# A change to a kernel

A Trainium2 kernel in raw Bass. Each change is traced through the code before it is run; then its result is given, and at the end why.

## The inputs

From the reference program:

~~~python
D_MODEL = 2048
BATCH = 1
SEQ = 256
DEPTH = 2
BRANCH_W = D_MODEL // 2
N_BRANCH = 4
CHUNK = 64
EPS = 1e-6
GDN_HEADS = 8
GDN_DK = BRANCH_W // GDN_HEADS
GDN_CONV = 4
GDN_QKV = 3 * BRANCH_W
HGRN_HEADS = 8
HGRN_DK = BRANCH_W // HGRN_HEADS
S5_GROUP = 16
S5_GROUPS = BRANCH_W // S5_GROUP
S5_STATE = 64
RET_HEADS = 8
RET_DK = BRANCH_W // RET_HEADS
ROPE_BASE = 10000.0
MAX_START = 4096
GATE_COLS = N_BRANCH * D_MODEL
SPLIT_SIZES = (GDN_QKV, GDN_HEADS, GDN_HEADS, BRANCH_W,
               BRANCH_W, BRANCH_W, BRANCH_W, BRANCH_W,
               BRANCH_W, BRANCH_W,
               BRANCH_W, BRANCH_W, BRANCH_W, BRANCH_W,
               GATE_COLS)
N_IN = sum(SPLIT_SIZES)
kernel_name = 'hybrid_gdn_hgrn2_s5_retention_gated_merge'
~~~

The reference program's inputs, by name, type and shape:

~~~text
x: float32 [1, 256, 2048]
positions: int32 [1, 256]
norm_w: float32 [2, 2048]
w_in: float32 [2, 2048, 22544]
gdn_conv_w: float32 [2, 3072, 4]
gdn_a_log: float32 [2, 8]
gdn_dt_bias: float32 [2, 8]
gdn_norm_w: float32 [2, 128]
hgrn_lb_logits: float32 [2, 1024]
hgrn_norm_w: float32 [2, 128]
s5_lambda_re: float32 [2, 64, 64]
s5_lambda_im: float32 [2, 64, 64]
s5_log_dt: float32 [2, 64]
s5_b_re: float32 [2, 64, 64, 16]
s5_b_im: float32 [2, 64, 64, 16]
s5_c_re: float32 [2, 64, 16, 64]
s5_c_im: float32 [2, 64, 16, 64]
s5_d: float32 [2, 1024]
s5_glu_w: float32 [2, 1024, 1024]
s5_glu_b: float32 [2, 1024]
w_branch: float32 [2, 4, 1024, 2048]
w_out: float32 [2, 2048, 2048]
final_norm_w: float32 [2048]
~~~

## The kernel

This version passes the check below. Parts that the changes do not touch are left out, as marked.

~~~python
import math
from contextlib import ExitStack
import numpy as np
import concourse.bass as bass
from concourse import mybir
P = 128
D_MODEL, SEQ, DEPTH = 2048, 256, 2
BRANCH_W = D_MODEL // 2
UNITS = BRANCH_W // P
KT = D_MODEL // P
KB = BRANCH_W // P
EPS = 1e-6
# ... lines 13 to 16 left out
ST = 4
# ... lines 18 to 32 left out
NB = len(BLOCKS) + 2
# ... lines 34 to 76 left out
GA_N, GB_N, HA_N, RA_N, SA_N = 20, 3, 11, 3, 4
# ... lines 78 to 115 left out
def trunk_kernel(nc, A, out):
# ... lines 117 to 120 left out
    with ctx:
# ... lines 122 to 149 left out
        ident, upto, neg_upto, after, mask_dt, mask_ds = (sq[:, a, :] for a in range(6))
# ... lines 151 to 157 left out
        ones = sb("ones", [P, P])
# ... lines 159 to 194 left out
        gnorm = sb("gnorm", [P, 4])
# ... lines 196 to 200 left out
        gk2, gq2 = (tt[:, 2 * n:2 * n + 2, :].rearrange("p a n -> p (a n)") for n in range(2))
# ... lines 202 to 205 left out
        vt = in_work(P)
# ... lines 207 to 254 left out
        GB, RA = bank("GB"), bank("RA")
        S4 = ctx.enter_context(nc.psum_tensor("S4", [P, ST, 512], f32))
        SA, SB, HA, GA = (S4[:, j, :] for j in range(ST))
        x_banks = (GA, HA, SA, SB, RA, PJ[1])
        gate_banks = ((SB, HA), (PJ[0], PJ[1]))
        branch_banks = ((GA, GB), (SA, RA))
        turn_banks = (SB, HA, GA, GB)
# ... lines 262 to 287 left out
        ga_w, ga_r = sem("ga_written"), sem("ga_read")
        gb_w, gb_r = sem("gb_written"), sem("gb_read")
        ha_w, ha_r = sem("ha_written"), sem("ha_read")
        ra_w, ra_r = sem("ra_written"), sem("ra_read")
        sa_w, sa_r = sem("sa_written"), sem("sa_read")
        spread_ready, dec_raised, dec_masked = sem("spread_ready"), sem("dec_raised"), sem("dec_masked")
        dec_logs, dec_s_ready = sem("dec_logs"), sem("dec_s_ready")
        conv_staged, conv_summed, conv_done = sem("conv_staged"), sem("conv_summed"), sem("conv_done")
# ... lines 296 to 321 left out
        def _(sp):
            sp.dma_start(x_tok[:, 1, :], XV[:, 1, :]).then_inc(x_in, 16)
            sp.dma_start(sq[:, :, :], A["c_squares"]).then_inc(squares_in, 16)
            for l in range(DEPTH):
# ... lines 326 to 330 left out
                def load_joint(i, base, u):
# ... lines 332 to 334 left out
                    for t, off in enumerate(JOINT):
# ... lines 336 to 383 left out
        def _(pool):
            pool.sem_inc(pj_read, 2)
            pool.sem_inc(split_used, RING)
            for s in raw_used + [ga_r, gb_r, ha_r, ra_r, sa_r, gdn_qkv_used, hgrn_used, ret_used, s5_used,
                                 bc_used, params_used]:
                pool.sem_inc(s, 1)
            def add_raw(i, n):
# ... lines 391 to 393 left out
                pool.dma_start(w_lo[i % RING][:, OWN:, :], raw_w[i % RING][:, OWN:, :], accum_op=ALU.add).then_inc(
                    low_landed, 16)
            def s5_matrices(n):
# ... lines 397 to 399 left out
                for a, name in enumerate(("s5_b_re", "s5_b_im")):
# ... lines 401 to 403 left out
                for a, name in enumerate(("s5_c_re", "s5_c_im")):
# ... lines 405 to 410 left out
                for a, (b, m) in enumerate(((0, 0), (1, 1), (0, 1), (1, 0))):
# ... lines 412 to 419 left out
                for g in range(2):
# ... lines 421 to 423 left out
                    nc.gpsimd.tensor_tensor(bview[rows_g, 1, :, g, :], b_t[rows_g, 2], b_t[rows_g, 3],
                                            ALU.add)
                pool.drain().then_inc(bc_padded, 1)
            for l in range(DEPTH):
# ... lines 428 to 454 left out
                for u in range(UNITS):
# ... lines 456 to 471 left out
                    nc.gpsimd.tensor_tensor(gnorm[:, :], gnorm[:, :], mhalf[:, 0:4], ALU.pow).then_inc(
# ... lines 473 to 482 left out
                    def inverse_root(ms):
                        nc.gpsimd.tensor_tensor(ms[:, 2:4], ms[:, 0:2], eps_p[:, :], ALU.add)
# ... lines 485 to 501 left out
        def _(act):
            A_ = nc.scalar.activation
            act.dma_start(x_tok[:, 0, :], XV[:, 0, :]).then_inc(x_in, 16)
            for n, name in enumerate(("s5_lambda_re", "s5_lambda_im")):
                act.dma_start(lam[:, n, :], A[name].rearrange("l (j g) p -> (l j) (g p)", g=2)).then_inc(s5_in, 16)
            act.dma_start(log_dt[:, :], A["s5_log_dt"].rearrange("l (j g) -> (l j) g", g=2)).then_inc(s5_in, 16)
            def square_x(c, a):
                return A_(gate_s[:, a, :], x_tok[:, a, c * WIDE:(c + 1) * WIDE], ACT.Square,
                          accum_out=x_sq[:, c, a:a + 1])
# ... lines 511 to 524 left out
            for l in range(DEPTH):
# ... lines 526 to 582 left out
                def delta_finish(v):
                    act.wait_ge(ga_w, (l * UNITS + v + 1) * GA_N)
                    A_(yT[:, 0, v, :], GA[:, 0:SEQ], ACT.Copy, scale=vec[:, V_GNW:V_GNW + 1]).then_inc(ga_r, 1)
                def spread_gates(v):
                    for a in range(2):
                        A_(g_wide[:, a, :], ones[:, :], ACT.Copy, scale=gate_g[:, a, ds(v, 1)])
                    act.drain().then_inc(spread_ready, 1)
                for u in range(UNITS):
# ... lines 591 to 593 left out
                    ga0, gb0 = n * GA_N, n * GB_N
                    ha0, sa0, cv0 = n * HA_N, n * SA_N, n * 3
# ... lines 596 to 609 left out
                        part = (1, 0, 2)[m]
                        return conv_w[:, ds(u + part * UNITS, 1), k:k + 1].rearrange("p a b -> p (a b)")
                    def silu_conv(m, square=None):
                        act.wait_ge(conv_summed, cv0 + (m + 1))
                        t = (gk, gq, gv)[m]
                        last = A_(t, t, ACT.Silu)
                        if square is not None:
                            act.drain()
                            last = A_(square, t, ACT.Square)
                        last.then_inc(conv_done, 1)
                    def square_sums(src, ms, scale):
                        for a in range(2):
                            last = A_(junk[:, a, :], src[:, a * P:(a + 1) * P], ACT.Square,
                                      scale=scale[a], accum_out=ms[:, a:a + 1])
                        return last
                    def gate_of(branch):
                        return yT[:, branch, ds(u, 1), :].rearrange("p a n -> p (a n)")
                    def copy_r(s):
                        act.wait_ge(ga_w, ga0 + (4 + 2 * (s - 1)))
                        A_(blocks_of(rr[:, 1, :], 1 << s), in_turn(tt[:, 0, :], tt[:, 1, :], 1 << s), ACT.Copy)
                        A_(rr[:, 0, :], GA[:, 0:P], ACT.Copy).then_inc(ga_r, 1)
                    def stage_joint(a):
                        if a == 0:
                            act.wait_ge(ret_used, n1)
                            act.wait_ge(joint_half, n1)
                        else:
                            act.wait_ge(split_used, s0 + (JOINT0 + JOINTS + RING))
                        A_(hrv[:, a, :, :], PJ[a][:, 0:2 * P].rearrange("p (t n) -> p t n", t=2), ACT.Copy)
                        A_(yT[:, 0:2, u, a * P:(a + 1) * P], PJ[a][:, 2 * P:4 * P].rearrange("p (t n) -> p t n", t=2),
                           ACT.Silu).then_inc(pj_read, 1)
                    def finish(branch, bank_, weight):
                        return A_(gate_of(branch), bank_[:, 0:SEQ], ACT.Copy, scale=vec[:, weight:weight + 1])
                    def stage_rope(m, b):
                        src = projected(b)
                        A_(rx[m][:, :], src, ACT.Copy)
                        A_(rsw[m][0:64, :], src[64:128, :], ACT.Copy)
                        A_(rsw[m][64:128, :], src[0:64, :], ACT.Copy).then_inc(pj_read, 1)
                        act.drain().then_inc(rope_staged, 1)
                    def stage_bc():
                        act.wait_ge(sa_w, sa0 + 1)
                        A_(bc_T[:, :, :], SA, ACT.Copy).then_inc(sa_r, 1)
                    def stage_u():
                        act.wait_ge(s5_used, n1)
                        A_(s_u[:, :], projected(B_SU), ACT.Copy).then_inc(pj_read, 1)
                        act.drain().then_inc(u_staged, 1)
                    ahead(0)
                    if u == 0:
                        stage_u()
                        ahead(1)
                        gate_logits()
                        if l:
                            stage_bc()
                        ahead(2)
                        gate_exps()
# ... lines 664 to 670 stand in the diff
                        stage_conv(B_GQ, 1)
                        act.drain().then_inc(conv_staged, 1)
                        ahead(5)
                        decays()
                        if n == 0:
                            stage_bc()
                        ahead(6)
                        silu_conv(1, gq2)
                        if n == 0:
                            act.wait_ge(s5_par_ready, 1)
                            phases(0)
                    else:
                        stage_bc()
                        delta_finish(u - 1)
                        stage_u()
                        ahead(1)
                        decays()
                        ahead(2)
# ... lines 689 to 695 stand in the diff
                        ahead(5)
                        silu_conv(1, gq2)
                        ahead(6)
                    A_(hsig[:, 0, :], projected(B_HF), ACT.Tanh, scale=0.5).then_inc(pj_read, 1)
                    act.drain()
                    if u == 0:
                        act.wait_ge(bounds_ready, l1)
                    act.wait_ge(hgrn_used, n1)
                    A_(hf[:, :], hsig[:, 0, :], ACT.Identity, scale=lb[:, u, 0:1], bias=lb[:, u, 1:2])
                    A_(hk[:, :], hsig[:, 0, :], ACT.Identity, scale=lb[:, u, 2:3], bias=lb[:, u, 0:1])
                    act.drain().then_inc(hf_hk_ready, 1)
                    ahead(7)
                    if n == 0:
                        sines(0)
                        cosines()
                    ahead(8)
                    if n == 0:
                        rope_sines()
                    A_(hq[:, :], projected(B_HQ), ACT.Silu).then_inc(pj_read, 1)
                    act.drain().then_inc(hq_staged, 1)
                    ahead(9)
                    copy_r(1)
                    ahead(10)
                    stage_conv(B_GV, 2)
                    act.drain().then_inc(conv_staged, 1)
                    ahead(11)
                    copy_r(2)
                    ahead(12)
                    ahead(13)
                    copy_r(3)
                    ahead(14)
                    ahead(15)
                    copy_r(4)
                    ahead(16)
                    ahead(17)
                    copy_r(5)
                    silu_conv(2)
                    ahead(18)
                    stage_joint(0)
                    stage_joint(1)
                    act.drain().then_inc(joint_staged, 1)
                    act.wait_ge(ha_w, ha0 + 9)
                    A_(h_att[:, 2, :], HA[:, 0:P], ACT.Copy)
                    A_(h_att1, HA[:, P:2 * P], ACT.Copy)
                    act.drain().then_inc(ha_r, 1)
                    act.wait_ge(gb_w, gb0 + 3)
                    for a in range(2):
                        A_(vb[:, a, :], GB[:, a * P:(a + 1) * P], ACT.Copy, scale=gfac[:, a:a + 1])
                    act.drain().then_inc(gb_r, 1)
                    ahead(19)
                    copy_r(6)
                    if u + 1 < UNITS:
                        spread_gates(u + 1)
                    ahead(20)
# ... lines 750 to 763 left out
                    act.wait_ge(ga_w, ga0 + 19)
                    square_sums(GA, g_ms, (gfac[:, 6:7], gfac[:, 7:8]))
# ... lines 766 to 874 left out
        def _(dve):
            TS, TT, STT = nc.vector.tensor_scalar, nc.vector.tensor_tensor, nc.vector.scalar_tensor_tensor
# ... lines 877 to 881 left out
            nc.vector.memset(ones[:, :], 1.0)
            nc.vector.memset(s5_par[:, :, STATE_ROWS:], 0.0)
            nc.vector.memset(mhalf[:, :], -0.5)
            nc.vector.memset(eps_p[:, :], EPS * P)
            nc.vector.memset(w_abp[:, 2 * KT * 2 * UNITS:].bitcast(f32), 0.0)
            def reduce_turns(dst, angle, n_buf):
                TS(n_buf, angle, 1.0 / TWO_PI, MAGIC, ALU.mult, ALU.add)
                dve.drain()
                TS(n_buf, n_buf, MAGIC, None, ALU.subtract)
                dve.drain()
                for c in (C1, C2, C3):
                    STT(angle, n_buf, -c, angle, ALU.mult, ALU.add)
                    dve.drain()
                TS(dst, angle, 1.0 / TWO_PI, 0.5, ALU.mult, ALU.min)
                dve.drain()
                return TS(dst, dst, -0.5, None, ALU.max)
# ... lines 898 to 907 left out
            def square_x(c, a, squares):
                xv = x_tok[:, a, c * WIDE:(c + 1) * WIDE]
                return STT(squares, xv, 1.0, xv, ALU.mult, ALU.mult, accum_out=x_sq[:, c, a:a + 1])
            def mean_part(n):
                dve.wait_ge(sq_ready, 2 * n - 1)
                TT(x_part[:, :], x_sq[:, 0, :], x_sq[:, 1, :], ALU.add)
                dve.drain()
                TT(x_part[:, :], x_part[:, :], x_sq[:, 2, :], ALU.add)
                dve.drain()
                TS(x_part[:, :], x_part[:, :], 1.0 / D_MODEL, EPS, ALU.mult, ALU.add)
                dve.drain()
            def mean_square(n):
                dve.wait_ge(sq_ready, 2 * n)
                STT(x_rs[:, :], x_sq[:, CHUNKS - 1, :], 1.0 / D_MODEL, x_part[:, :], ALU.mult, ALU.add).then_inc(
                    ms_ready, 1)
            def rope_angles():
# ... lines 924 to 927 left out
                TS(rope_at, rope_at, ccols[:, 0:1], None, ALU.mult)
                dve.drain()
                reduce_turns(rms, rope_at, rope_n).then_inc(rope_ready, 1)
            def rope_factors():
                dve.wait_ge(rope_done, 1)
                TS(rope_cos[:, :], rope_cos[:, :], -1.0, 1.0, ALU.mult, ALU.add)
                TS(rope_sin[:, :], rope_sin[:, :], ccols[:, 1:2], None, ALU.mult)
                dve.drain()
            def s5_growth():
                dve.wait_ge(s5_act, 2)
                TS(L(2), L(2), 0.5, None, ALU.min)
                TT(L(5), L(4), L(4), ALU.mult)
                TS(L(6), L(0), 0.5, None, ALU.is_gt)
                TS(L(7), s5_rows[:, 0, :], -1.0, None, ALU.add)
# ... lines 942 to 944 left out
                TS(L(8), L(2), -1.0, 1.0, ALU.mult, ALU.add)
                TS(L(5), L(5), -2.0, None, ALU.mult)
                TT(L(10), L(10), L(11), ALU.add)
# ... lines 948 to 951 left out
                STT(L(8), L(2), 2.0, L(8), ALU.mult, ALU.mult)
# ... lines 953 to 957 left out
                TT(L(8), L(8), L(7), ALU.add)
                TS(L(9), L(5), 1.0, None, ALU.add)
# ... lines 960 to 966 left out
            def s5_ratio():
                TT(L(8), L(8), L(9), ALU.mult)
                dve.drain()
                TT(L(8), L(8), L(5), ALU.add)
# ... lines 971 to 976 left out
                TT(L(5), L(5), L(6), ALU.add)
# ... lines 978 to 982 left out
            def s5_params():
                dve.wait_ge(s5_rowsT, 1)
                CP(s5_par[:, :, 0:STATE_ROWS], GB[:, P:P + 4 * STATE_ROWS].rearrange("p (a n) -> p a n", a=4))
                dve.drain().then_inc(s5_par_ready, 1)
            def diagonal(n):
                dve.wait_ge(rms_ready, n)
                for a in range(2):
                    TS(am[:, a, :], ident, x_rs[:, a:a + 1], None, ALU.mult)
# ... lines 991 to 995 left out
            for l in range(DEPTH):
# ... lines 997 to 1001 left out
                CP(vec[:, :], GB[:, 0:V_ROWS]).then_inc(vec_ready, 1)
# ... lines 1003 to 1008 left out
                def s5_phases(n):
                    dve.wait_ge(phase_rounded, n + 1)
                    STT(s5_re, s5_im, MAGIC, s5_re, ALU.subtract, ALU.subtract).then_inc(phase_ready, 1)
                for i in range(KT // 2):
                    dve.wait_ge(h_hi_ready, l * (KT // 2) + i + 1)
                    for j in range(2):
                        k = 2 * i + j
                        last = STT(h_lo[:, k, :], x_banks[i % XBANKS][:, j * SEQ:(j + 1) * SEQ],
# ... lines 1017 to 1027 left out
                def gate_sums():
# ... lines 1029 to 1036 left out
                    TT(gate_t[:, 1], ab[:, :, UNITS:2 * UNITS],
                       dt_bias[:, :].unsqueeze(1).to_broadcast([P, 2, UNITS]), ALU.add)
                    dve.drain()
                    TS(gate_t[:, 3], gate_t[:, 1], 0.0, None, ALU.max)
                    STT(gate_t[:, 2], gate_t[:, 1], -1.0, gate_t[:, 1], ALU.mult, ALU.max)
                    dve.drain().then_inc(dve_p, 1)
                def gate_steps():
                    dve.wait_ge(act_p, l1)
                    TS(gate_t[:, 0], gate_t[:, 0], 1.0, None, ALU.add)
                    TT(gate_t[:, 3], gate_t[:, 3], gate_t[:, 2], ALU.add)
# ... lines 1047 to 1049 left out
                    STT(gate_g[:, :, :], gate_t[:, 3], -1.0, a_log[:, :].unsqueeze(1).to_broadcast([P, 2, UNITS]),
                        ALU.mult, ALU.mult).then_inc(g_ready, 1)
                def bounds():
                    if l == 0:
                        dve.wait_ge(consts_in, 16 * 5)
                    TT(lb_t[:, 2, :], lb_t[:, 0, :], lb_t[:, 1, :], ALU.add)
# ... lines 1056 to 1061 left out
                    STT(lb_t[:, 1, :], lb_t[:, 1, :], lsel[:, ds(l, 1)], lb_t[:, 0, :], ALU.mult, ALU.add)
# ... lines 1063 to 1065 left out
                    TS(lb[:, :, 0], lb_t[:, 2, :], -0.5, 0.5, ALU.mult, ALU.add)
                    TS(lb[:, :, 1], lb_t[:, 2, :], 0.5, 0.5, ALU.mult, ALU.add)
                    TS(lb[:, :, 2], lb_t[:, 2, :], 0.5, -0.5, ALU.mult, ALU.add)
                    dve.drain().then_inc(bounds_ready, 1)
                def gate_columns():
                    dve.wait_ge(gc_written, l1)
                    G16 = RA[:, 0:2 * UNITS].rearrange("p (a u) -> p u a", a=2)
                    TS(unit_cols[:, :, C_GC0:C_GC1 + 1], G16, 1.0, None, ALU.mult)
                    TS(unit_cols[:, :, C_NGC0:C_NGC1 + 1:2], G16, -1.0, None, ALU.mult)
                    TS(unit_cols[:, :, C_SUF0], RA[:, 2 * UNITS:3 * UNITS], 1.0, None, ALU.mult)
                    dve.drain().then_inc(cols_ready, 1)
                def ret_variance(v):
# ... lines 1078 to 1084 left out
                    TS(r_rs[:, :], r_mv[:, :, 1], EPS, None, ALU.add)
                    dve.drain().then_inc(r_var_ready, 1)
                def ret_normalize(v):
                    dve.wait_ge(r_rs_ready, l * UNITS + v + 1)
                    for a in range(2):
                        TS(r_o[:, a, :], RA[:, a * P:(a + 1) * P], r_mv[:, a, 0:1], r_rs[:, a:a + 1],
# ... lines 1091 to 1097 left out
                for u in range(UNITS):
                    n = l * UNITS + u
                    n1 = n + 1
                    ga0, gb0, ha0 = n * GA_N, n * GB_N, n * HA_N
                    ra0, sa0, cv0 = n * RA_N, n * SA_N, n * 3
                    def gated_heads(o, bank_, rs, branch):
                        for a in range(2):
                            STT(o[:, a, :], bank_[:, a * P:(a + 1) * P], rs[:, 2 + a:3 + a],
# ... lines 1106 to 1109 left out
                    def conv_taps(m):
                        dve.wait_ge(conv_staged, cv0 + (m + 1))
                        t = (gk, gq, gv)[m]
                        for k in range(CONV - 2, -1, -1):
                            last = STT(t, conv_in[m][:, k:k + SEQ], tap(m, k), t, ALU.mult, ALU.add)
# ... lines 1115 to 1123 left out
                    def invert(s):
                        if s + 1 < LEVELS:
                            level_mask(s + 1)
                        dve.wait_ge(ga_w, ga0 + (5 + 2 * (s - 1)))
                        if s + 1 < LEVELS:
                            for m in range(2):
                                t = in_turn(tt[:, 2 * m, :], tt[:, 2 * m + 1, :], 1 << s)
                                TT(t, t, blocks_of(GA[:, m * P:(m + 1) * P], 1 << s), ALU.subtract)
                        else:
                            t = tt[:, 1:4:2, P // 2:P]
                            TT(t, t, GA[:, 0:P].rearrange("p (a n) -> p a n", a=2), ALU.subtract)
                        dve.drain().then_inc(ga_r, 1)
                    def s5_turn(half):
# ... lines 1137 to 1139 left out
                        dve.wait_ge(sa_w, sa0 + (2 + half))
# ... lines 1141 to 1143 left out
                        TT(s5_q[:, 2:4], re, s5_sin[:, j], ALU.mult).then_inc(sa_r, 1)
                        dve.drain()
                    def s5_add(half):
                        j = slice(2 * half, 2 * half + 2)
                        TT(s5_re[:, j], s5_p[:, 0:2], s5_q[:, 0:2], ALU.add)
                        TT(s5_im[:, j], s5_p[:, 2:4], s5_q[:, 2:4], ALU.subtract)
                        dve.drain()
                    def s5_scan(half):
                        for j in range(2 * half, 2 * half + 2):
                            mag = s5_par[:, 0, ds(l * STATE_TILES + u * ST + j, 1)].to_broadcast([P, SEQ])
                            for v in (s5_re, s5_im):
                                nc.vector.tensor_tensor_scan(v[:, j, :], mag, v[:, j, :], 0.0, ALU.mult, ALU.add)
                    def s5_back(step):
                        dve.drain()
                        a, b, c, op = ((s5_p, s5_re, s5_cos, ALU.mult), (s5_q, s5_im, s5_sin, ALU.mult),
                                       (s5_p, s5_p, s5_q, ALU.subtract), (s5_re, s5_re, s5_sin, ALU.mult),
                                       (s5_im, s5_im, s5_cos, ALU.mult), (s5_q, s5_im, s5_re, ALU.add))[step]
# ... lines 1161 to 1189 left out
                    def rope(m):
# ... lines 1191 to 1194 left out
                        last = TT(rx[m][:, :], rx[m][:, :], rsw[m], ALU.add)
                        return last
                    def decay_logs():
                        dve.wait_ge(gb_w, gb0 + 1)
                        for a in range(2):
                            row, at = GB[:, a * P:(a + 1) * P], unit_cols[:, u, C_GC0 + a:C_GC0 + a + 1]
                            TS(dec_t[:, 2 * a, :], row, at, 0.0, ALU.subtract, ALU.min)
                            TS(dec_s[:, a, :], row, at, 0.0, ALU.subtract, ALU.max)
                        TS(dec_t[:, 1, :], GB[:, P:2 * P], unit_cols[:, u, C_SUF0:C_SUF0 + 1], None, ALU.add).then_inc(
                            gb_r, 1)
                        dve.drain().then_inc(dec_logs, 1)
                    if u == 0:
                        ahead(0)
                        if n == 0:
                            s5_ratio()
                        ahead(1)
                        gate_sums()
                        if n:
                            dve.wait_ge(sincos_ready, n1)
                            s5_turn(0)
                        gate_steps()
                        if n:
                            s5_add(0)
                        else:
                            s5_params()
                        ahead(2)
                        gate_columns()
                        conv_taps(0)
                        ahead(3)
                        if n:
                            s5_turn(1)
                        ahead(4)
                        conv_taps(1)
                        ahead(5)
                        if n:
                            s5_add(1)
                        decay_logs()
                        bounds()
                        ahead(6)
                        if n == 0:
                            rope_angles()
                            s5_phases(0)
                    else:
                        ahead(0)
                        decay_logs()
                        ahead(1)
                        ret_variance(u - 1)
                        dve.wait_ge(sincos_ready, n1)
                        s5_turn(0)
                        ret_normalize(u - 1)
                        ahead(2)
                        s5_add(0)
                        conv_taps(0)
                        ahead(3)
                        ahead(4)
                        s5_turn(1)
                        conv_taps(1)
# ... lines 1252 to 1259 stand in the diff
                    dve.wait_ge(gnorm_ready, n1)
                    TT(gfac[:, 0:2], gnorm[:, 0:2], unit_cols[:, u, C_BETA0:C_BETA1 + 1], ALU.mult)
                    TS(gfac[:, 6:8], gnorm[:, 2:4], DK_SCALE, None, ALU.mult)
                    dve.drain()
                    TT(gfac[:, 2:4], gfac[:, 0:2], gnorm[:, 0:2], ALU.mult)
                    dve.drain()
                    TS(gfac[:, 4:6], gfac[:, 2:4], -1.0, None, ALU.mult)
                    dve.wait_ge(ga_w, ga0 + 1)
                    dve.wait_ge(dec_s_ready, n1)
                    for a in range(2):
                        STT(am[:, a, :], GA[:, a * P:(a + 1) * P], gfac[:, 2 + a:3 + a], dec_s[:, a, :],
                            ALU.mult, ALU.mult)
                    TT(kx[:, :], GA[:, 2 * P:3 * P], dec_t[:, 1, :], ALU.mult).then_inc(ga_r, 1)
                    dve.drain()
                    TT(xm[0][:, :, :], am[:, :, :], lower[:, 0, :].unsqueeze(1).to_broadcast([P, 2, P]), ALU.mult)
                    ahead(7)
                    dve.wait_ge(ga_w, ga0 + 2)
                    dve.wait_ge(dec_masked, n1)
                    TT(g_att[:, :, :].rearrange("p a n -> p (a n)"), GA[:, 0:3 * P],
                       dec_t[:, :, :].rearrange("p a n -> p (a n)"), ALU.mult)
                    dve.drain().then_inc(ga_r, 1)
                    ahead(8)
                    TT(tt[:, 0:4:2, :], ident.unsqueeze(1).to_broadcast([P, 2, P]), xm[0][:, :, :], ALU.subtract)
                    dve.wait_ge(ga_w, ga0 + 3)
                    CP(am[:, 1, :], GA[:, 2 * P:3 * P])
                    STT(tt[:, 1:4:2, :], GA[:, 0:2 * P].rearrange("p (a n) -> p a n", a=2), -1.0,
                        ident.unsqueeze(1).to_broadcast([P, 2, P]), ALU.mult, ALU.add)
                    dve.drain()
                    level_mask(1)
                    dve.drain().then_inc(ga_r, 1)
                    if u:
                        s5_scan(0)
                        ahead(9)
                        s5_scan(1)
                        invert(1)
                        dve.wait_ge(hq_staged, n1)
                        h_scores(0)
                        ahead(10)
                        h_scores(1)
                        ahead(11)
                        invert(2)
                        h_scores(2)
                        ahead(12)
                        h_scores(3)
                        ahead(13)
                    else:
                        if n == 0:
                            dve.wait_ge(sincos_ready, n1)
                            s5_turn(0)
                            ahead(9)
                            s5_add(0)
                        else:
                            ahead(9)
                        ahead(10)
# ... lines 1314 to 1355 left out
                    dve.wait_ge(ga_w, ga0 + 16)
                    CP(vn[:, 0, :], GA[:, 0:P])
# ... lines 1358 to 1360 left out
                    dve.wait_ge(ga_w, ga0 + 17)
                    STT(vt[:, :], GA[:, 0:P], gfac[:, 5:6], vb[:, 1, :], ALU.mult, ALU.add)
# ... lines 1363 to 1369 left out
                    dve.wait_ge(ga_w, ga0 + 18)
                    CP(vn[:, 1, :], GA[:, 0:P])
# ... lines 1372 to 1377 left out
                    dve.wait_ge(sa_w, sa0 + 4)
                    STT(yT[:, 2, ds(u, 1), :].rearrange("p a n -> p (a n)"), s_u[:, :],
                        vec[:, ds(u + V_S5D, 1)], SA[:, 0:SEQ], ALU.mult, ALU.add).then_inc(sa_r, 1)
# ... lines 1381 to 1388 left out
                    gated_heads(g_o, GA, g_ms, 0)
# ... lines 1390 to 1402 left out
                def mix_branch(q):
# ... lines 1404 to 1409 left out
                    if m:
                        dve.drain()
                        TT(mv, mv, gate_s, ALU.add)
# ... lines 1413 to 1417 left out
                def residual(c):
                    if c == CHUNKS - 1:
                        dve.wait_ge(x_half, l1)
                        xv = x_tok[:, 0, c * WIDE:(c + 1) * WIDE]
                        TT(xv, xv, out_banks[c % 2][0][:, :], ALU.add).then_inc(x_summed, 1)
                        dve.wait_ge(split_used, p0 + (OUT_SLOT0 + (c + 1) * GATE_SLOTS + RING))
                        xv = x_tok[:, 1, c * WIDE:(c + 1) * WIDE]
                        TT(xv, xv, out_banks[c % 2][1][:, :], ALU.add).then_inc(x_summed, 1)
# ... lines 1426 to 1430 left out
                    for a in range(2):
                        xv = x_tok[:, a, c * WIDE:(c + 1) * WIDE]
                        TT(xv, xv, out_banks[c % 2][a][:, :], ALU.add).then_inc(x_summed, 1)
# ... lines 1434 to 1493 left out
            for a in range(2):
                last = TS(x_tok[:, a, n], x_tok[:, a, n], x_rs[:, a:a + 1], None, ALU.mult)
            last.then_inc(final_ready, 1)
            n = slice((CHUNKS - 1) * WIDE, CHUNKS * WIDE)
            for a in range(2):
                last = STT(x_tok[:, a, n], x_tok[:, a, n], x_rs[:, a:a + 1], final_w[:, n], ALU.mult, ALU.mult)
            last.then_inc(final_ready, 1)
        @block.tensor
        def _(pe):
            def MM(o, w, m, start=True, stop=True):
                return nc.tensor.matmul(o, w, m, start=start, stop=stop)
# ... lines 1505 to 1511 left out
            for l in range(DEPTH):
# ... lines 1513 to 1515 left out
                MM(GB[:, 0:V_ROWS], vec_rows[:, :], ident[0:V_ROWS, 0:V_ROWS]).then_inc(vec_rowsT, 1)
# ... lines 1517 to 1529 left out
                def s5_rows_turn():
                    pe.wait_ge(s5_rows_ready, 1)
                    for a in range(4):
                        last = MM(GB[:, P + a * STATE_ROWS:P + (a + 1) * STATE_ROWS], s5_rows[:, a, :],
                                  ident[0:STATE_ROWS, 0:STATE_ROWS])
# ... lines 1535 to 1543 left out
                def ab_turn():
                    pe.wait_ge(ab_staged, l1)
                    for a in range(2):
                        last = MM(RA[:, SEQ + a * AB:SEQ + (a + 1) * AB], abT[:, a * P:(a + 1) * P], ident[0:AB, 0:AB])
                    last.then_inc(ab_written, 1)
                def gate_sums():
                    pe.wait_ge(g_ready, l1)
                    MM(RA[:, 0:2 * UNITS], upto, gate_g[:, :, :].rearrange("p a u -> p (a u)"))
                    MM(RA[:, 2 * UNITS:3 * UNITS], after, gate_g[:, 0, :]).then_inc(gc_written, 1)
                for u in range(UNITS):
                    n = l * UNITS + u
                    n1 = n + 1
                    pj0, ga0, gb0, ha0 = n * NB, n * GA_N, n * GB_N, n * HA_N
                    ra0, sa0, cv0 = n * RA_N, n * SA_N, n * 3
                    r0 = rl + u * USES
                    def project(i):
                        b, h = i // 2 if i < JOINT0 else (i - JOINTS) // 2, i % 2
                        o = PJ[b % 2]
                        if h == 0:
                            pe.wait_ge(pj_read, pj0 + (block_read(b) + 1))
                        def is_split(j):
                            pe.wait_ge(raw_used[j % RING], r0 + (j // RING + 2))
                        is_split(i)
                        for k in range(HALF):
                            if i in DMA_LOW and k == OWN:
                                pe.wait_ge(low_landed, 16 * lows_made(n, i))
                            if u == 0 and b == 0 and k % 2 == 0:
                                pe.wait_ge(h_ready, x0 + (h * HALF + k) // 2 + 1)
                            last = three_pass(o[:, 0:SEQ], lambda k: (w_hi[i % RING][:, k, :], w_lo[i % RING][:, k, :]),
                                              k, lambda k: (h_hi[:, h * HALF + k, :], h_lo[:, h * HALF + k, :]),
                                              h == 0 and k == 0, h == 1 and k == HALF - 1)
                        last.then_inc(split_used, 1)
                    def project_joint(i):
                        pe.wait_ge(raw_used[i % RING], r0 + (i // RING + 2))
                        w = [t[i % RING][:, :, :].rearrange("p k n -> p (k n)") for t in (w_hi, w_lo)]
                        order = [(a, j) for a in range(2) for j in range(2)]
                        if i in DMA_LOW:
                            order = [(a, j) for j in range(2) for a in range(2)]
                        for a, j in order:
                            if i == JOINT0 and j == 0:
                                pe.wait_ge(pj_read, pj0 + (JOINT0 // 2 + a + 1))
                            if i in DMA_LOW and (a, j) == (0, 1):
                                pe.wait_ge(low_landed, 16 * lows_made(n, i))
                            k = 2 * (i - JOINT0) + j
                            wh, wl = (t[:, j * WIDE:(j + 1) * WIDE] for t in w)
                            mh, ml = (t[:, k, a * P:(a + 1) * P] for t in (h_hi, h_lo))
                            MM(PJ[a][:, :], mh, wh, k == 0, False)
                            MM(PJ[a][:, :], mh, wl, False, False)
                            last = MM(PJ[a][:, :], ml, wh, False, k == KT - 1)
                            if a == 0 and k == KT - 1:
                                last.then_inc(joint_half, 1)
                        last.then_inc(split_used, 1)
                    def gdn_bank(stage):
                        pe.wait_ge(ga_r, ga0 + (stage + 1))
                    def g_rows():
                        pe.wait_ge(spread_ready, n1)
                        pe.wait_ge(gb_r, gb0 + 1)
                        for a in range(2):
                            last = MM(GB[:, a * P:(a + 1) * P], g_wide[:, a, :], upto)
                        last.then_inc(gb_w, 1)
# ... lines 1604 to 1614 stand in the diff
                        for a in range(2):
                            MM(GA[:, a * P:(a + 1) * P], gk[:, a * P:(a + 1) * P], gk[:, a * P:(a + 1) * P])
                        MM(GA[:, 2 * P:3 * P], gk[:, 0:P], gk[:, P:2 * P]).then_inc(ga_w, 1)
                    def g_values():
                        pe.wait_ge(conv_done, cv0 + 3)
                        pe.wait_ge(gb_r, gb0 + 3)
                        for a in range(2):
                            last = TR(GB[:, a * P:(a + 1) * P], gv[:, a * P:(a + 1) * P], ident)
                        last.then_inc(gb_w, 1)
                    def g_gram_q():
                        gdn_bank(1)
                        MM(GA[:, 0:2 * P], gk[:, 0:P], gq)
                        MM(GA[:, 2 * P:3 * P], gk[:, P:2 * P], gq[:, P:2 * P]).then_inc(ga_w, 1)
                    def g_first():
                        gdn_bank(2)
                        TR(GA[:, 0:P], xm[0][:, 1, :], ident)
                        TR(GA[:, P:2 * P], xm[0][:, 0, :], ident)
                        TR(GA[:, 2 * P:3 * P], am[:, 1, :], ident).then_inc(ga_w, 1)
                    def g_tx(s):
                        gdn_bank(3 + 2 * (s - 1))
                        MM(blocks_of(GA[:, 0:P], 1 << s), xm[s % 2][:, 0, :],
                           in_turn(tt[:, 2, :], tt[:, 3, :], 1 << s)).then_inc(ga_w, 1)
                    def g_txt(s):
                        gdn_bank(4 + 2 * (s - 1))
                        if s + 1 < LEVELS:
                            MM(GA[:, 0:P], rr[:, 0, :], rr[:, 1, :])
                            MM(GA[:, P:2 * P], rr[:, 1, :], rr[:, 0, :]).then_inc(ga_w, 1)
                        else:
                            MM(GA[:, 0:P // 2], rr[:, 0, :], rr[:, 1, P // 2:P])
                            MM(GA[:, P // 2:P], rr[:, 1, :], rr[:, 0, P // 2:P]).then_inc(ga_w, 1)
                    def g_new0():
                        gdn_bank(15)
                        MM(GA[:, 0:P], tt[:, 3, :], vb[:, 0, :]).then_inc(ga_w, 1)
                    def g_cross():
                        gdn_bank(16)
                        MM(GA[:, 0:P], kx[:, :], vn[:, 0, :]).then_inc(ga_w, 1)
                    def g_new1():
                        gdn_bank(17)
                        MM(GA[:, 0:P], tt[:, 1, :], vt[:, :]).then_inc(ga_w, 1)
                    def attend(o, att, val):
                        MM(o[:, 0:P], att[0], val[:, 0, :])
                        MM(o[:, P:2 * P], att[1], val[:, 0, :], True, False)
                        return MM(o[:, P:2 * P], att[2], val[:, 1, :], False, True)
                    def to_channels(o, src, used):
                        TR(o[:, 0:P], src[:, 0, :], ident).then_inc(used, 1)
                        return TR(o[:, P:2 * P], src[:, 1, :], ident)
                    def g_out():
                        gdn_bank(18)
                        attend(GA, [g_att[:, m, :] for m in range(3)], vn).then_inc(ga_w, 1)
                    def g_turn(v):
                        pe.wait_ge(ga_r, (l * UNITS + v + 1) * GA_N)
                        to_channels(GA, g_o, gdn_qkv_used).then_inc(ga_w, 1)
                    def s_turn():
                        pe.wait_ge(bc_padded, n1)
                        pe.wait_ge(sa_r, sa0 + 1)
                        for a in range(4):
                            last = TR(SA[:, a * P:(a + 1) * P], bc_pad[:, a, :], ident)
                        last.then_inc(sa_w, 1)
                    def s_bu(half):
                        pe.wait_ge(u_staged, n1)
                        pe.wait_ge(sa_r, sa0 + (2 + half))
# ... lines 1676 to 1683 left out
                    def s_bu_all():
                        pe.wait_ge(u_staged, n1)
                        pe.wait_ge(sa_r, sa0 + 2)
                        pe.wait_ge(ha_r, ha0 + 1)
                        pe.wait_ge(ga_r, ga0 + 1)
# ... lines 1689 to 1696 left out
                    def s_cx():
                        pe.wait_ge(x_re_im_ready, n1)
                        pe.wait_ge(sa_r, sa0 + 4)
# ... lines 1700 to 1702 left out
                            last = MM(SA[rows_, 0:SEQ], bc_T[:, 3, rows_], s5_q[:, j, :], False, True)
                        last.then_inc(sa_w, 1)
                    def h_pairs(stage):
                        if stage == 0:
                            pe.wait_ge(hq_staged, n1)
                            pe.wait_ge(hf_hk_ready, n1)
                        pe.wait_ge(ha_r, ha0 + (stage + 1))
                        if stage == 0:
                            MM(HA[:, 0:P], hk[:, P:2 * P], hq[:, P:2 * P])
                            MM(HA[:, P:2 * P], hk[:, 0:P], hq[:, 0:P]).then_inc(ha_w, 1)
                        else:
                            s = 1 << (stage - 1)
                            MM(HA[:, 0:P].rearrange("p (a b s) -> p a b s", a=2, s=s),
                               h_w, halves_of(hk[:, P:2 * P], hq[:, s:P], s)).then_inc(ha_w, 1)
                    def h_cross():
                        pe.wait_ge(ha_r, ha0 + 9)
                        MM(HA[:, 0:P], hk[:, 0:P], hq[:, P:2 * P])
                        TR(HA[:, P:2 * P], h_att[:, 0, :], ident).then_inc(ha_w, 1)
                    def h_out():
                        pe.wait_ge(joint_staged, n1)
                        pe.wait_ge(ha_r, ha0 + 10)
                        attend(HA, (h_att[:, 1, :], h_att[:, 2, :], h_att1), hv).then_inc(ha_w, 1)
                    def h_turn():
                        pe.wait_ge(ha_r, ha0 + 11)
                        to_channels(HA, h_o, hgrn_used).then_inc(ha_w, 1)
                    def r_scores():
                        pe.wait_ge(roped, n1)
                        pe.wait_ge(ra_r, ra0 + 1)
                        MM(RA[:, 0:2 * P], rx[1][:, 0:P], rx[0][:, :])
                        MM(RA[:, 2 * P:3 * P], rx[1][:, P:2 * P], rx[0][:, P:2 * P]).then_inc(ra_w, 1)
                    def r_out(v):
                        pe.wait_ge(joint_staged, l * UNITS + v + 1)
                        pe.wait_ge(ra_r, (l * UNITS + v) * RA_N + 2)
                        attend(RA, [r_att[:, m, :] for m in range(3)], rv).then_inc(ra_w, 1)
                    def r_turn(v):
                        pe.wait_ge(ra_r, (l * UNITS + v + 1) * RA_N)
                        to_channels(RA, r_o, ret_used).then_inc(ra_w, 1)
                    if u == 0:
                        project(0)
                        project(1)
                        ab_project()
                        if l:
                            s_turn()
                        project(2)
                        ab_turn()
                        if l:
                            s_bu_all()
                        project(3)
                        if l == 0:
                            s5_rows_turn()
                        project(4)
                        gate_sums()
                        project(5)
                        g_rows()
# ... lines 1757 to 1762 stand in the diff
                    else:
                        project(0)
                        s_turn()
                        g_turn(u - 1)
                        g_rows()
                        project(1)
                        r_out(u - 1)
                        project(2)
                        s_bu_all()
                        project(3)
                        r_turn(u - 1)
# ... lines 1774 to 1782 stand in the diff
                    g_first()
                    project(10)
                    g_tx(1)
                    if n == 0:
                        s_bu(1)
                    project(11)
                    g_txt(1)
                    h_pairs(0)
                    project_joint(12)
                    g_tx(2)
                    h_pairs(1)
                    project_joint(13)
                    g_txt(2)
                    h_pairs(2)
                    project_joint(14)
                    g_tx(3)
                    h_pairs(3)
                    project_joint(15)
                    g_txt(3)
                    h_pairs(4)
                    project_joint(16)
                    g_tx(4)
                    h_pairs(5)
                    project_joint(17)
                    g_txt(4)
                    h_pairs(6)
                    project_joint(18)
                    g_tx(5)
                    h_pairs(7)
                    project_joint(19)
                    g_txt(5)
                    h_cross()
                    g_values()
                    project(20)
                    g_tx(6)
                    project(21)
                    g_txt(6)
                    h_out()
                    project(22)
                    g_new0()
                    project(23)
                    g_cross()
                    project(24)
                    g_new1()
                    h_turn()
                    project(25)
                    g_out()
                    r_scores()
                    s_cx()
                    project(26)
                    project(27)
                p0, pr, q0 = sl + POST_SPLIT0, rl + UNITS * USES, l * STEPS
                def slot_ready(i):
# ... lines 1836 to 1862 left out
                def branch(q, i):
                    hi, lo = y_parts(MERGE_ORDER[q % N_BRANCH])
                    if i == 0:
# ... lines 1866 to 1868 left out
                        if q == 1:
                            pe.wait_ge(sa_r, l1 * UNITS * SA_N + 1)
                            pe.wait_ge(ra_r, l1 * UNITS * RA_N + 1)
                    wide(branch_slot(q) + i, branch_banks[q % 2], 2 * i, hi, lo, i == 0, i == BRANCH_SLOTS - 1)
                def turn(i):
# ... lines 1874 to 1876 left out
                    for j in range(2):
                        for a in range(2):
                            last = TR(turn_banks[i % 4][:, j * SEQ + a * P:j * SEQ + (a + 1) * P],
                                      merged[:, a, (2 * i + j) * P:(2 * i + j + 1) * P], ident)
# ... lines 1881 to 1895 left out
                pe.wait_ge(gb_r, l1 * UNITS * GB_N + 1)
# ... lines 1897 to 1943 left out
~~~

## The check

Each version is built for the chip and then run in the instruction-level simulator with its race detector on. The run must end, and the outputs must be finite and agree with the reference within bounds. A version can fail by a data race, a semaphore race, a deadlock, NaN or inf, wrong values, a read of memory that it has not written, or a refusal by the build. The simulator fills memory that was never written with NaN and refuses most reads of bytes that still belong to an earlier tile.

## Change 1, to the kernel above

~~~diff
--- before.py
+++ after.py
@@ -664,7 +664,7 @@
                         stage_conv(B_GK, 0)
                         act.drain().then_inc(conv_staged, 1)
                         ahead(3)
-                        silu_conv(0, gk2)
+                        silu_conv(0)
                         act.wait_ge(g_ready, l1)
                         spread_gates(0)
                         ahead(4)
@@ -689,7 +689,7 @@
                         stage_conv(B_GK, 0)
                         act.drain().then_inc(conv_staged, 1)
                         ahead(3)
-                        silu_conv(0, gk2)
+                        silu_conv(0)
                         ahead(4)
                         stage_conv(B_GQ, 1)
                         act.drain().then_inc(conv_staged, 1)
@@ -1252,8 +1252,14 @@
                         ret_finish(u - 1)
                         ahead(5)
                         s5_add(1)
+                    dve.wait_ge(ga_w, ga0 + 1)
+                    for a in range(2):
+                        STT(vt[:, :], GA[:, a * P:(a + 1) * P], 1.0, ident, ALU.mult, ALU.mult,
+                            accum_out=gnorm[:, a:a + 1])
+                        dve.drain()
+                    TS(gnorm[:, 0:2], gnorm[:, 0:2], EPS, None, ALU.add)
                     dve.wait_ge(gb_w, gb0 + 2)
-                    TS(gnorm[:, :], GB[:, 0:4], EPS, None, ALU.add).then_inc(gb_r, 1)
+                    TS(gnorm[:, 2:4], GB[:, 0:2], EPS, None, ALU.add).then_inc(gb_r, 1)
                     dve.drain().then_inc(gsum_ready, 1)
                     if u:
                         ahead(6)
@@ -1604,11 +1610,11 @@
                     def g_norms():
                         pe.wait_ge(conv_done, cv0 + 2)
                         pe.wait_ge(gb_r, gb0 + 2)
-                        for m, t in enumerate((gk2, gq2)):
-                            for a in range(2):
-                                last = MM(GB[:, 2 * m + a:2 * m + a + 1], t[:, a * P:(a + 1) * P], ones[:, 0:1])
+                        for a in range(2):
+                            last = MM(GB[:, a:a + 1], gq2[:, a * P:(a + 1) * P], ones[:, 0:1])
                         last.then_inc(gb_w, 1)
                     def g_gram_k():
+                        pe.wait_ge(conv_done, cv0 + 1)
                         gdn_bank(0)
                         if n:
                             pe.wait_ge(sa_r, sa0 + 3)
@@ -1757,6 +1763,7 @@
                         if l == 0:
                             s_turn()
                         project(6)
+                        g_gram_k()
                         if l == 0:
                             s_bu(0)
                         project(7)
@@ -1774,9 +1781,9 @@
                         project(4)
                         project(5)
                         project(6)
+                        g_gram_k()
                         project(7)
                     g_norms()
-                    g_gram_k()
                     project(8)
                     g_gram_q()
                     project(9)
~~~

### Trace

1. The hunks, in order.
 - ACT, `u == 0`: `silu_conv(0, gk2)` becomes `silu_conv(0)`. The square into gk2 (`tt[:, 0:2]`) goes, and conv_done is raised by the Silu itself.
 - ACT, `u > 0`: the same.
 - DVE: a wait on `ga_w >= ga0 + 1`, two STTs from GA and `ident` into vt with `accum_out` into `gnorm[:, 0:2]`, and a TS adding EPS. The GB read shrinks to `GB[:, 0:2]`, written to `gnorm[:, 2:4]`.
 - PE `g_norms`: only two matmuls, from gq2, into `GB[:, 0:2]`.
 - PE `g_gram_k`: a new wait on `conv_done >= cv0 + 1`.
 - PE order: `g_gram_k()` moves from after `g_norms()` to after `project(6)`, in both branches.

2. Removed square. Does anything still read gk2? Its printed reader was `for m, t in enumerate((gk2, gq2))`, now gone. gk2 is `tt[:, 0:2, :]`. Before `g_tx(1)` uses tt, DVE writes `tt[:, 0:4:2, :]` and `tt[:, 1:4:2, :]`, all four planes. No hole is left. gq2 is still written by `silu_conv(1, gq2)` and covers `tt[:, 2:4]`. Its older reader, `g_new0` with `tt[:, 3, :]`, is finished before ACT passes `ga_w >= ga0 + 19` in the earlier unit. Closed.

3. conv_done counts. For n = 0, cv0 = 0: `silu_conv(0)` makes 1, `silu_conv(1, gq2)` makes 2, `silu_conv(2)` makes 3. `g_gram_k` waits for 1, `g_norms` for 2, `g_values` for 3. For n = 1 the numbers are 4, 5, 6; for n = 15 they are 46, 47, 48. All increments come from ACT, whose queue the Trainium skill gives as strict FIFO. The increment is on the Silu that writes gk, and the skill's PSUM page states that an engine-attached update fires on completion. Thus gk is complete when PE reads it.

4. Is gk safe from later writes? `g_gram_q` still reads it after the moved Gram, and the next unit rewrites gk only later. The earlier Gram only ends its reading sooner. Closed.

5. GA before the moved write. `gdn_bank(0)` waits for `ga_r >= ga0 + 1`. At n = 0 that is the Pool's initial increment. At n = 1, `delta_finish(0)` must have made it 21, and ACT does that at the start of the unit, before `stage_u()`. The x_banks use of GA is before `h_ready`, which `project(0)` and `project(1)` await at `u == 0`. Closed.

6. GA is also the fourth S4 bank, filled by `s_bu_all`. The guard in `g_gram_k` is `pe.wait_ge(sa_r, sa0 + 3)` for n > 0. For n = 1, sa0 = 4: sa_r starts the unit at 5, `stage_bc` makes 6, `s5_turn(0)` 7, `s5_turn(1)` 8. The wait for 7 therefore covers `s5_turn(0)` only. Does `s5_turn(1)` read GA? Previously `g_norms` also stood in front, with `conv_done >= cv0 + 2`, which needs `conv_taps(1)`, which DVE issues after `s5_turn(1)`. That second cover is now gone. The bank choice is in left-out lines (1137 to 1143 and 1689 to 1696). The printed guard reads as GA belonging to half 0, while `s_cx`, on SA, waits for `sa0 + 4`. This fits SA and SB being held by half 1. It stays as the one open risk in PSUM; nothing printed shows a conflict.

7. At n = 0 `g_gram_k` now precedes `s_bu(0)`. Could `s_bu(0)` overwrite GA? Its result is read by `s5_turn(0)` after `ahead(8)`, while the former order wrote the Gram on GA after `s_bu(0)` and before that read. If the two had shared GA, the S5 values would already have been destroyed. `s_bu` also waits on sa_r, not ga_r. So they are in different banks.

8. Deadlock. DVE now waits for `ga_w >= ga0 + 1` before `gb_w >= gb0 + 2`. PE raises ga_w after `project(6)`, earlier than gb_w, which follows `project(7)`. `ahead(6)` on DVE for `u > 0` was already behind the gb_w wait, so it cannot be needed for `project(6)` or `project(7)`.
 `g_gram_k` itself needs conv_done 1. This comes from ACT after `ahead(3)` and from DVE `conv_taps(0)` after `ahead(2)`; both precede the new DVE wait. It also needs sa_r from `s5_turn(0)`, which DVE issues after `ahead(1)`. B_GK must be projected before `project(6)`: ACT stages it before its `ahead(3)`, and the old PE order already required both convolutions ahead of the DVE norm. B_GK precedes B_GQ in staging, and conv 2 was needed right after `project(7)`, so conv 1 by block 2 (slots 4, 5) at the latest is consistent. No cycle appears.

9. GA between Gram and release. ga_r is raised only by `TT(kx[:, :], ...)`, after the new STTs in DVE order. `g_gram_q` waits through `gdn_bank(1)` for `ga0 + 2`. So PE cannot overwrite GA under the new reads, and `am` and kx still find the raw Gram afterwards. ga_r still gets one increment at this stage. No other printed engine touches GA there.

10. Are the new STT operands legal? in0 is PSUM, in1 is `ident` in SBUF: one PSUM tensor input, 128 partitions, start partition 0. The output is SBUF. The form mult, mult with `accum_out` is the one `square_x` uses for sums. Each STT is followed by `dve.drain()`, so the vt rewrite and the accumulator columns are ordered, and the EPS TS reads completed sums. The TS on `gnorm[:, 2:4]` touches other columns, and a drain precedes `gsum_ready`.

11. Values. `GA[:, a*P:(a+1)*P]` is gk_a transposed times gk_a, contracted over 128 channels, so entry (t, t) is the sum of gk squared for token t. Multiplying by ident and summing gives exactly the old k norm per half, with fp32 accumulation. Off-diagonals are finite and become 0. Columns 0:2 stay k, and 2:4 stay q: `GB[:, a:a + 1]` from gq2 goes to `gnorm[:, 2:4]`. `gfac[:, 0:2]` and `gfac[:, 6:8]` read them so. GB columns 0:2 are both written; 2:4 are no longer read.

12. gnorm reuse. The Pool's previous pow is complete because DVE passed `gnorm_ready` in that unit, and its reads of gnorm are drained. gb_r retains its single increment at this point.

13. vt as scratch. The older reader is `g_new1` with `vt[:, :]`; DVE waited for `ga_w >= ga0 + 18` in that unit before proceeding. Its real value is written later, at `ga_w >= ga0 + 17`, over the scratch. But vt comes from `in_work(P)`, whose other tenants are left out; an early-unit live tenant there would be overwritten. Nothing printed shows one.

14. Weighing. Counts, bank release and arithmetic close. The riskiest new access is the early Gram write on GA for n > 0, closed by `pe.wait_ge(sa_r, sa0 + 3)` if GA holds half 0; the early vt write comes second. If the first failed, a race on GA would be the first symptom. The forecast is a pass.

Verdict before the run: it passes the check (chance of passing: 72 in 100).

### Result

The version failed with a data race.

~~~text
PsumBankConflict: PSUM bank conflict (core 0): PE WRITE(S4) and the earlier DVE READ(S4) both use PSUM bank 7, partitions 0-31, and nothing orders them: the earlier instruction is DVE instruction #292 and engine PE is only synchronized with DVE instructions through #286.
Prior Instruction I-9136 : DVE TensorTensor out=[dt.float32@region_set+5632:[[6144, 128], [1, 512]]] in=[dt.float32@S4_set+1024:[[2048, 128], [512, 2], [1, 256]], dt.float32@region_set+1536:[[6144, 128], [1, 512]]] op=AluOpType.mult  update:S[sa_read]++1
Current Instruction I-15968 :  PE Matmult wait:S[sa_read]>=7 out=[dt.float32@S4_set+1536:[[2048, 128], [1, 128]]] in=[dt.float32@mix_set:[[1024, 128], [1, 128]], dt.float32@mix_set:[[1024, 128], [1, 128]]] start_tensor_calc=True stop_tensor_calc=True tile_size=(128, 128) tile_position=(0, 0) 
~~~

## Trying a fix

The PE write at S4+1536 is `g_gram_k` on GA, waiting for sa_read >= 7. The DVE read starts at S4+1024 and spans two banks 512 apart, HA and GA, into `s5_q[:, 2:4]`: the last TT of `s5_turn`, likely with half 1. For n = 1, sa0 = 4: sa_r starts at 5, `stage_bc` makes 6, `s5_turn(0)` 7 and `s5_turn(1)` 8. So `sa0 + 3` covers only half 0, and step 6's bank assignment was wrong. Formerly `g_norms` stood in front, and its wait on `cv0 + 2` covered `s5_turn(1)` through `conv_taps(1)`; moving `g_gram_k()` after `project(6)` removed that. The repair must make PE wait for `sa0 + 4`. Changing the guard does this and keeps the early Gram.

~~~diff
--- before.py
+++ after.py
@@ -1618,5 +1618,5 @@
                         gdn_bank(0)
                         if n:
-                            pe.wait_ge(sa_r, sa0 + 3)
+                            pe.wait_ge(sa_r, sa0 + 4)
                         for a in range(2):
                             MM(GA[:, a * P:(a + 1) * P], gk[:, a * P:(a + 1) * P], gk[:, a * P:(a + 1) * P])
~~~

The increment to `sa0 + 4` sits on the reported read itself, so it and the earlier DVE reads of S4 finish before the Gram write. No later sa_r increment is needed. The new risk is a deadlock: for u > 0 `s5_turn(1)` follows `ahead(4)`. But `g_gram_q` after `project(8)` already needs DVE past `ahead(6)`, so by the same spacing `ahead(4)` likely needs no more than `project(6)`. A hidden tenant of vt remains the second risk; a pass is likely. Chance of passing: 85 in 100.

The patched version passed the check.

The run confirms the guard `sa0 + 4` and shows no deadlock or fault from the vt scratch; the patched version was not run on a chip. The patch cures the fault, since that count is raised by the conflicting read itself. It gives up the overlap of the early Gram with `s5_turn(1)` for n > 0. The half and the `ahead` spacing were guesses at left-out lines, marked likely. No other printed place needs mending. The sentence that the repair must make PE wait for `sa0 + 4` was too strong: a wait in `g_gram_k` for `conv_done >= cv0 + 2` would also have ordered the pair, through `conv_taps(1)`.

## Why change 1 failed

The rule comes from the code: `SA, SB, HA, GA = (S4[:, j, :] for j in range(ST))` makes GA plane 3 of the tensor that `s5_turn` reads, so a write to GA must follow the last turn that reads that plane, not merely a turn.

In the passing kernel `g_norms` ran first. Its wait for the second convolution put `s5_turn(1)` before the Gram for n > 0, for `u == 0` and `u > 0` alike. The wait that the change added to `g_gram_k` needs only `conv_taps(0)`, which gives no such order.

A chip is exposed too (not run): the Gram could overwrite S5 data before it is read, and the Trainium skill's PSUM page says that a TensorE write meeting a VectorE read in one bank and quadrant raises `PSUM_COLLISION`, with mostly wrong data read.

The trace in hindsight. Step 6 went wrong. It counted correctly that 7 covers `s5_turn(0)` only and saw that the cover through `conv_done >= cv0 + 2` was gone, then assigned the banks backwards: "This fits SA and SB being held by half 1". That was read out of the old guard and out of the `s_cx` wait, neither of which names a bank for a half.

Printed lines pointed the other way. The tuple `SA, SB, HA, GA` numbers GA as plane 3, and `s5_add` uses `j = slice(2 * half, 2 * half + 2)`, so half 1 takes state tiles 2 and 3. `s_bu_all` waits on both `ha_r` and `ga_r`, as a write to those banks would need. The bank index in `s5_turn` itself is left out, so until the message came this was likely rather than certain, and enough to doubt the guard.

Step 14 then counted "bank release" among the things that close, which is false for n > 0, and rested its pass on "if GA holds half 0", which is false. The vt doubt of step 13 is no fault the check found: the patched version keeps that scratch write.

To carry over. When a PSUM write is moved ahead of a block whose waits stood before it, find the last reader of that bank from the plane index, and check that a remaining wait reaches that reader's own increment, or one ordered after the read, rather than trusting the guard already there.
